# A change to a kernel

A Trainium2 kernel in raw Bass. Each change is traced through the code before it is run; then its result is given, and at the end why.

## The inputs

From the reference program:

~~~python
D_MODEL = 1024
BATCH = 1
SEQ = 256
DEPTH = 1
GRID_W = 64
CTX_LEN = 256
HEAD_DIM = 128
N_Q_HEADS = 8
N_KV_HEADS = 2
Q_PER_KV = N_Q_HEADS // N_KV_HEADS
Q_BLOCK = 128
ROPE_THETA = 10000.0
GLA_HEADS = 4
GLA_DK = D_MODEL // (2 * GLA_HEADS)
GLA_DV = D_MODEL // GLA_HEADS
GLA_GATE_RANK = 16
GLA_GATE_NORM = 16.0
GLA_CHUNK = 64
D_FF = 4 * D_MODEL
EPS = 1e-6
IN_SIZES = (
    N_KV_HEADS * HEAD_DIM,
    N_KV_HEADS * HEAD_DIM,
    GLA_HEADS * GLA_DK,
    GLA_HEADS * GLA_DV,
    GLA_GATE_RANK,
    GLA_GATE_RANK,
    N_Q_HEADS * HEAD_DIM,
    GLA_HEADS * GLA_DK,
    GLA_HEADS * GLA_DV,
    D_MODEL,
    D_MODEL,
)
N_CTX_GROUPS = 6
D_IN = int(sum(IN_SIZES))
IN_OFFSETS = tuple(int(o) for o in np.cumsum(IN_SIZES)[:-1])
CTX_COLS = int(sum(IN_SIZES[:N_CTX_GROUPS]))
N_MIXERS = 2
MLSTM_HEADS = 4
MLSTM_DK = 128
MLSTM_DV = D_MODEL // MLSTM_HEADS
MLSTM_CHUNK = 128
QK_WIDTH = MLSTM_HEADS * MLSTM_DK
V_WIDTH = MLSTM_HEADS * MLSTM_DV
PLE_DIM = 256
def setup_inputs(seed=0):
    out = dict(first_inputs(seed))
    for name, value in second_inputs(seed + 1).items():
        if name != "x":
            out[name + "_2"] = value
    return out
def setup_inputs(seed=0):
    import zlib
    import numpy as np
    out = dict(_drawn_inputs(seed))
    spreads = {}
    factors = {'norm1': 8.0,
     'q_norm': 39.29,
     'k_norm': 37.984,
     'b_gk_fwd': 8.0,
     'w_gk_bwd': 2.804,
     'b_gk_bwd': 8.0,
     'gla_norm': 22.524,
     'norm2': 17.589,
     'norm_ple_2': 200.0,
     'ple_gate_b_2': 200.0,
     'norm_mix_2': 44.96,
     'norm_mlp_2': 8.0,
     'mlstm_head_norm_2': 64.0,
     'p_2': 8.0,
     'mlstm_b_gates_2': 4.643,
     'ple_w_2': 8.0,
     'ple_gate_w_2': 8.0}
    for name, (base, spread) in spreads.items():
        noise = np.random.default_rng([zlib.crc32(name.encode()), seed]).standard_normal(out[name].shape)
        drawn = base * np.exp(spread * noise) if base else spread * noise
        out[name] = jnp.asarray(drawn.astype(out[name].dtype))
    for name, factor in factors.items():
        out[name] = (out[name] * factor).astype(out[name].dtype)
    return out
~~~

## The kernel

This version passes the check below. Parts that the changes do not touch are left out, as marked.

~~~python
from contextlib import ExitStack
import concourse.bass as bass
from concourse import mybir
import numpy as np
F32 = mybir.dt.float32
F32R = mybir.dt.float32r
U8 = mybir.dt.uint8
I32 = mybir.dt.int32
NO_SIGN = 0x7FFFFFFF
ALU = mybir.AluOpType
ACT = mybir.ActivationFunctionType
AX = mybir.AxisListType.X
P = 128
D = 1024
KC = D // P
T = 256
TT = T // P
NC = 512
RAW = 4
EPS = 1e-6
HD = 128
QH, KVH = 8, 2
GH = 4
DV = 256
RANK = 16
QK_SCALE = float(HD) ** -0.5
GATE_NORM = 16.0
FF_STEPS = 8
LEVELS = [128, 64, 32, 16, 8, 4, 2, 1]
LOWEST = -87.0
# ... lines 31 to 37 stand in the diff
FOUR_TILES = ("gv0", "gv1", "kv")
FEATURE_MAJOR = ("gq", "mq", "mk")
# ... lines 40 to 47 left out
SPLIT = MIXER1 + mlp_tiles("a") + MIXER2 + mlp_tiles("b") + TAIL
# ... lines 49 to 56 stand in the diff
    if n == "lr":
        return [("lr", 0)]
    if n == "gk":
        return [("b", 0), ("b", 1), ("a", 2), ("a", 3)]
    if n in FOUR_TILES:
        return [("a", t) for t in range(4)]
    if n in FEATURE_MAJOR:
        return [("b", 0), ("b", 1)]
    if n == "pw":
        return [("p", (t, j)) for j in range(2) for t in range(2)]
    return [("a", 0), ("a", 1)]
N_ATT = QH * TT
N_LVL = len(LEVELS)
PER_HEAD = N_LVL + 1
N_ITEMS = GH * PER_HEAD
# ... lines 72 to 77 stand in the diff
        self.steps, self.sums = steps, []
# ... lines 79 to 82 left out
    def group(self, n, g):
        return [("mm", n, g, q) for q in range(pieces(n, g))]
    def woven(self, n, side=(), ada=None):
        parts = [(g, q) for g in range(len(group_kinds(n))) for q in range(pieces(n, g))]
        rounds, cuts, sums = (((0, 3, 6, 9), (1, 4, 7, 10), ()) if len(parts) == 16 else
                              ((0, 2, 3, 5), (1, 3, 4, 6), ()) if ada is None else
                              ((0, 1, 2, 3), (1, 2, 3, 4), (4, 5, 6, 7)))
        after = SPLIT[SPLIT_AT[n] + 1]
# ... lines 91 to 157 left out
    return out + [m(GH - 1, 3), m(GH - 1, 4)]
# ... lines 159 to 179 stand in the diff
    a, b, c = (round(parts * i) for i in (2, 4, 6))
    p.woven("kv", lv[:a])
# ... lines 182 to 196 left out
    p.sums = []
# ... lines 198 to 206 left out
    last = lambda j, t: ("last", "a", j, t)
# ... lines 208 to 225 left out
    half = lambda i: [("round", e, i), ("cut", e, i)]
# ... lines 227 to 236 left out
    cuts = lambda n, js: [(kind, n, j) for j in js for kind in ("round", "cut")]
# ... lines 238 to 246 left out
PLAN1, PLAN2, PLAN3 = mixer1_plan(), mixer2_plan(), tail_plan()
# ... lines 248 to 256 left out
CUTS1 = [("pw", s[1]) if s[0] == "pcut" else (s[1] if s[0] == "cut" else f"ada{s[1]}", s[2])
         for s in PLAN1 if s[0] in ("cut", "ada", "pcut")]
CUTS = list(CUTS1)
# ... lines 260 to 265 stand in the diff
TURN_AT = {n: i for i, n in enumerate(TURNS)}
SHIFTED = ("n0", "n1", "n2")
# ... lines 268 to 275 stand in the diff
HEADS_OF = {x: [f"{x}{h}" for h in range(GH)] for x in ("gla", "mix")}
STAT_AT = {n: i for i, n in enumerate(["n0", "n1", "k", "q"] + HEADS_OF["gla"] + ["n2", "n3", "mix0", "mix1"]
# ... lines 278 to 282 left out
RES_AT = {"n2": 0, "n3": 4, "n4": 8, "n5": 12, "out": 16}
PIECES = [(t, j) for j in range(2) for t in range(TT)]
OUT_PIECES = [(t, j) for t in range(TT) for j in range(2)]
OUT_HALVES = [(0, NC)], [(0, NC)], [(0, NC)], [(0, NC // 2), (NC // 2, NC)]
QK_BLOCKS = (tuple(zip(range(4), (7, 6, 4, 5))), ((4, 7), (5, 6)))
# ... lines 288 to 294 stand in the diff
            return ctx.enter_context(nc.sbuf_tensor(name, shape, dt))
        def sem(name):
            return ctx.enter_context(nc.semaphore(name))
        raw = sb("raw", [P, RAW, 2, NC])
        w_hi = sb("w_hi", [P, 2, 8, NC], F32R)
        w_lo = sb("w_lo", [P, 2, 8, NC], F32R)
        act_hi = sb("act_hi", [P, KC, 2 * T], F32R)
        act_lo = sb("act_lo", [P, KC, 2 * T], F32R)
# ... lines 303 to 307 left out
        res = sb("res", [P, TT, D])
        arena = sb("arena", [P, 16, 1024])
        rows = sb("rows", [P, 2, D])
        cols = sb("cols", [P, N_COLS])
        mods = sb("mods", [P, 48, 2])
        gains = sb("gains", [P, 3, KC])
        rope = sb("rope", [P, TT, 2, HD])
        consts = sb("consts", [P, 6, P])
        lvl_mask = sb("lvl_mask", [P, N_LVL - 1, P], U8)
        stat = sb("stat", [P, 8, 16])
        mg = sb("mg", [P, 10, 16])
        gate_row = sb("gate_row", [P, 16])
# ... lines 320 to 326 stand in the diff
        def slots(first, n=1):
            return arena[:, first:first + n, :].rearrange("p s n -> p (s n)")
        def tiles2(first):
            return slots(first, 2).rearrange("p (t n) -> p t n", t=2)
        x_norm, x_norm2 = tiles2(14), tiles2(2)
        ctx_in = tiles2(10)
        junk = slots(9)
        gv = arena[:, 0:4, :]
        ada_row = slots(2, 2)
# ... lines 336 to 338 left out
        kv = slots(7, 2).rearrange("p (t n) -> p t n", t=4)
# ... lines 340 to 394 left out
        turn_y = slots(12, 2).rearrange("p (b k t) -> p b k t", b=4, t=P)
# ... lines 396 to 399 left out
        def crossed(d, m, w):
# ... lines 401 to 409 stand in the diff
                return mo[:, :, j * NC:(j + 1) * NC]
# ... lines 411 to 423 left out
        raw_in = [sem(f"raw_in{i}") for i in range(RAW)]
        ada_in = [sem(f"ada_in{p}") for p in range(EARLY_UNITS)]
        strips_done = sem("strips_done")
        unit_cut = sem("unit_cut")
# ... lines 428 to 434 stand in the diff
        small_hi_done, small_lo_done = sem("small_hi_done"), sem("small_lo_done")
# ... lines 436 to 438 left out
        silu_sig, silu_ready, mods_ready = sem("silu_sig"), sem("silu_ready"), sem("mods_ready")
        row_out, row_turned = sem("row_out"), sem("row_turned")
        ada_sum_done = sem("ada_sum_done")
        gain_ready = sem("gain_ready")
        sq_act, var_ready, guess_ready = sem("sq_act"), sem("var_ready"), sem("guess_ready")
        norm_ready = sem("norm_ready")
        turned, turn_y_dve, turn_y_act, turn_hi, turn_done = (
            sem("turned"), sem("turn_y_dve"), sem("turn_y_act"), sem("turn_hi"), sem("turn_done"))
# ... lines 447 to 479 left out
        def wait_cut(eng, u):
            eng.wait_ge(unit_cut, u + 1)
# ... lines 482 to 484 left out
        def gain_shift(name):
            return {"n0": (gains[:, 0], mods[:, 0:KC, 0]), "n1": (gains[:, 1], mods[:, 0:KC, 1]),
                    "n2": (gains[:, 2], mods[:, 24:32, 0])}[name]
        def wait_landed(eng, round_, slot):
            eng.wait_ge(raw_in[slot], 16 * round_ + 16)
        def wait_used(eng, n):
            if n[1] == "u":
                eng.wait_ge(hid_done, UP0[n[0]] + 2 * int(n[2:]) + 2)
            elif n[1] == "d":
                eng.wait_ge(down_done, (FF_STEPS - 1) * "ab".index(n[0]) + int(n[2:]) + 1)
            else:
                last = len(group_kinds(n)) - 1
                eng.wait_ge(group_done, GROUP_AT[n, last] + 1)
# ... lines 498 to 515 stand in the diff
                    wait_cut(sp, RAW * i + (first - RAW + s))
                    sp.dma_start(raw[:, s], stream[RAW * i + (first + s)]).then_inc(raw_in[s], 16)
            for u in range(first + rounds * RAW, N_UNITS):
                wait_cut(sp, u - RAW)
                sp.dma_start(raw[:, u % RAW], stream[u]).then_inc(raw_in[u % RAW], 16)
# ... lines 521 to 523 left out
            sp.wait_ge(stored, 32 * TT)
        @block.gpsimd
        def _(pool):
            def cuts(tiles):
                for n in tiles:
                    if CUTS[UNIT_AT[n] - 1][0] not in POOL_CUTS:
# ... lines 530 to 536 stand in the diff
            pool.wait_ge(strips_done, EARLY_UNITS)
            pool.dma_start(consts[:, 1:6], a["consts"][:, 1:6]).then_inc(params_in, 16)
# ... lines 539 to 564 left out
        def _(pe):
# ... lines 566 to 586 left out
            def mm(n, g, q):
# ... lines 588 to 590 left out
                if n in ("pg0", "pg1") and q == 0:
                    pe.wait_ge(res_ready, RES_AT["n5"] + 1 + PIECES.index((i % 4 // 2, i % 2)))
# ... lines 593 to 600 stand in the diff
                    if n == "wba0":
                        pe.wait_ge(ot_lo, QH)
                    if n in ("lr", "pw"):
                        pe.wait_ge(small_lo_done, 2 if n == "lr" else 3)
                base = T if n in RIGHT_HALF else 0
# ... lines 606 to 613 stand in the diff
                    if tile in GT_TILES:
                        last = ada_fin(o, tile)
                    else:
                        pe.wait_ge(ada_sum_done, ADA_ORDER.index(tile) + 1)
# ... lines 618 to 643 left out
                elif kind == "a":
                    for k in (2 * q, 2 * q + 1):
                        if g == 0 and k % 2 == 0:
                            wait_chunks(k)
                        if n == "wo0" and k % 4 == 0:
# ... lines 649 to 666 stand in the diff
                    for k in range(4 * (q % 2), 4 * (q % 2) + 4):
# ... lines 668 to 673 left out
            def turn(name, quarters=range(4)):
                i = TURN_AT[name]
                source = res if name in SCALED_LATER else x_norm2 if name == "n2" else x_norm
                if name == "n3" and quarters[0] == 0:
                    pe.wait_ge(relu_done, UP0["b"])
                for b in quarters:
                    t, half = b % TT, b // TT
                    keep_awake(psum[3 if name == "n1" else 7], AWAKE.get((name, b), 0))
                    if name in SCALED_LATER:
                        pe.wait_ge(res_ready, RES_AT[name] + b + 1)
                        if name == "n4":
# ... lines 685 to 691 stand in the diff
                        last = pe.transpose(psum[4 + b][:, k * P:(k + 1) * P], source[:, t, c:c + P], ident)
                    last.then_inc(turned, 1)
                keep_awake(psum[3 if name == "n1" else 0], AWAKE.get((name, "end", quarters[-1]), 0))
# ... lines 695 to 962 left out
            def m_head(part, h):
# ... lines 964 to 983 left out
                elif part == "c":
# ... lines 985 to 1000 left out
                    for (d, t), parts in terms.items():
                        if t == 0:
                            continue
                        for n, (j, c) in enumerate(parts):
# ... lines 1005 to 1050 stand in the diff
                elif kind == "qkturn":
                    qk_turn(step[1])
# ... lines 1053 to 1073 left out
        def _(act):
            chained = [0]
            def chain(ins):
                chained[0] += 1
                ins.then_inc(act_chain, 1)
                act.wait_ge(act_chain, chained[0])
            def exp_ln_set():
                act.preload_act_table_set("natural_log_exp_and_others")
            def hi_part(o, i):
                return act.activation(o, i, ACT.Copy)
            def split_unit(n, j):
                t, u = SPLIT_AT[n], UNIT[n, j]
                if t >= 2 and SPLIT[t - 2][1:] == "d7":
                    if j % 2 == 0:
                        act.wait_ge(acc_done, 4 * "ab".index(SPLIT[t - 2][0]) + 2 + j)
                elif j == 0 and t >= 2:
                    wait_used(act, SPLIT[t - 2])
                wait_landed(act, u // RAW, u % RAW)
                hi_part(w_hi[:, t % 2, 2 * j:2 * j + 2], raw[:, u % RAW]).then_inc(hi_done, 1)
# ... lines 1093 to 1095 left out
            def evac(n, g):
# ... lines 1097 to 1149 left out
                act.activation(o, i, ACT.Copy, scale=scale).then_inc(evac_act, 1)
            def square_sum(name, source):
# ... lines 1152 to 1158 stand in the diff
                                         ACT.Square, accum_out=stat[:, 4, 2 * t + j:2 * t + j + 1])
# ... lines 1160 to 1184 left out
            def turn(name, quarters=range(4)):
                i, y = TURN_AT[name], turn_y
                half = T if name == "n1" else 0
                for b in quarters:
                    if name in SHIFTED and b % 2 == 0:
                        gain, shift = gain_shift(name)
# ... lines 1191 to 1197 stand in the diff
                                                 scale=gain[:, at:at + 1], bias=shift[:, at:at + 1])
                        ins.then_inc(turn_y_act, 1)
                    wait_block(act, name, b)
                    c = half + (b % TT) * P
                    hi_part(act_hi[:, 4 * (b // TT):4 * (b // TT) + 4, c:c + P], y[:, b]).then_inc(turn_hi, 1)
# ... lines 1203 to 1352 left out
            def m_gates(part):
# ... lines 1354 to 1359 left out
                elif part == 3:
                    act.wait_ge(mg_max, 1)
                    hi_part(mg_cut[0], mg_t[:, 1, :].rearrange("p (d t) -> p d t", d=2)).then_inc(mg_hi, 1)
                    act.wait_ge(mg_md, 1)
                    act.activation(mg[:, 9, :], mg[:, 8, :], ACT.Exp, scale=-1.0).then_inc(mg_em, 1)
            def m_head(part, h):
                if part == "a":
# ... lines 1367 to 1376 stand in the diff
                    evac(step[1], step[2])
# ... lines 1378 to 1387 stand in the diff
                    act.wait_ge(cc_in, 16)
# ... lines 1389 to 1397 stand in the diff
                    hi_part(mg_w[:, :, 0:16], small[:, 256:384].rearrange("p (k n) -> p k n", k=KC)).then_inc(small_hi_done, 1)
                    hi_part(pick_r[0:GH, :], ident[0:GH, 0:GH]).then_inc(pick_ready, 1)
                elif kind == "pload":
                    act.wait_ge(p_loaded, 16)
                    act.wait_ge(small_lo_done, 2)
                    hi_part(small_hi[:, 0:512], p_in).then_inc(small_hi_done, 1)
# ... lines 1404 to 1472 left out
        def _(dve):
            chained = [0]
            def chain(ins):
                chained[0] += 1
                ins.then_inc(dve_chain, 1)
                dve.wait_ge(dve_chain, chained[0])
            def lo_part(o, x, hi):
                return dve.tensor_tensor(o, x, hi.bitcast(F32), ALU.subtract)
            def split_unit(n, j):
                t, u = SPLIT_AT[n], UNIT[n, j]
                s = slice(2 * j, 2 * j + 2)
                if n in POOL_CUTS:
# ... lines 1485 to 1491 stand in the diff
                    split_unit(n, j)
            def ada(tile, j):
# ... lines 1494 to 1533 left out
            def norm_sums(name, source):
                dve.wait_ge(sq_act, SQ_AT[name] + 1)
                pairs = stat[:, 4, 0:4].rearrange("p (t j) -> p t j", t=TT)
                chain(dve.tensor_tensor(stat[:, 4, 0:TT], pairs[:, :, 0], pairs[:, :, 1], ALU.add))
                rstd(name, TT, D)
# ... lines 1539 to 1545 stand in the diff
                if name == "n2":
# ... lines 1547 to 1556 left out
            def turn(name, quarters=range(4)):
                i, y = TURN_AT[name], turn_y
                half = T if name == "n1" else 0
                if name in SHIFTED:
                    gain, shift = gain_shift(name)
                else:
                    at = {"n3": C_MIX, "n4": C_MLP, "n5": C_PLE}[name]
                    gain = cols[:, at:at + KC]
                def lo(b):
                    dve.wait_ge(turn_hi, BLOCK_AT[name, b] + 1)
                    c = half + (b % TT) * P
                    s = slice(4 * (b // TT), 4 * (b // TT) + 4)
                    lo_part(act_lo[:, s, c:c + P], y[:, b], act_hi[:, s, c:c + P]).then_inc(turn_done, 1)
                for b in quarters:
                    if name in SHIFTED and b % 2 == 1:
                        continue
                    dve.wait_ge(turned, 4 * i + b + 1)
                    if name == "n1":
                        dve.wait_ge(turn_done, BLOCK_AT["n0", b] + 1)
                    if name in SHIFTED:
                        for k in range(4):
                            at = 4 * (b // TT) + k
                            ins = dve.tensor_scalar(y[:, b, k], psum[4 + b][:, k * P:(k + 1) * P], gain[:, at:at + 1],
                                                    shift[:, at:at + 1], ALU.mult, ALU.add)
                    else:
                        s = slice(4 * (b // TT), 4 * (b // TT) + 4)
# ... lines 1583 to 1590 stand in the diff
                    if name in SHIFTED:
                        if b > quarters[0]:
                            lo(b - 2)
                            lo(b - 1)
                    elif b > quarters[0]:
                        lo(b - 1)
                if name in SHIFTED:
                    lo(quarters[-1] - 1)
                lo(quarters[-1])
# ... lines 1600 to 1828 left out
            def merge(name, h, part):
# ... lines 1830 to 1856 left out
                elif part == 5:
                    dve.wait_ge(head_hi, n + 1)
                    turned_ = lambda v: v[:, 2 * h:2 * h + 2, T:2 * T].rearrange("p k (t i) -> p t k i", t=TT)
                    lo_part(turned_(act_lo), x.rearrange("p t (k i) -> p t k i", k=2),
                            turned_(act_hi)).then_inc(head_lo, 1)
            def cut_step(tag, up_, i):
# ... lines 1863 to 1869 stand in the diff
                for g in range(2):
                    dve.wait_ge(relu_done, 2 * i + (UP0[tag] + g + 1))
                    dve.tensor_tensor(hid_h[:, g], hid_r[:, g], hid_r[:, g], ALU.mult).then_inc(hsq_done, 1)
                for g in range(2):
# ... lines 1874 to 1876 left out
                    lo_part(act_lo[:, s, T:2 * T], hid_h[:, g].rearrange("p (b t) -> p b t", b=2),
                            act_hi[:, s, T:2 * T]).then_inc(hlo_done, 1)
            def mlp(tag, name):
# ... lines 1880 to 1886 stand in the diff
                    turn(name, (2, 3))
# ... lines 1888 to 2021 left out
            for step in PLAN1 + [("mlp", "a")] + PLAN2 + [("mlp", "b")] + PLAN3:
# ... lines 2023 to 2035 stand in the diff
                elif kind == "early":
                    chain(dve.memset(silu_m[:, :, :], 0.0))
                    dve.wait_ge(silu_sig, 1)
                    dve.tensor_tensor(silu_m[:, :, 0:2], silu_c[:, :, :], silu_e[:, :, :], ALU.mult).then_inc(silu_ready, 1)
                    dve.wait_ge(silu_ready, 1)
                    dve.tensor_copy(silu_c[:, :, :], silu_m[:, :, 0:2])
                elif kind == "prepare":
# ... lines 2043 to 2047 left out
                    dve.tensor_tensor(pick[0:32, :], ident[0:32, 0:16], ident[0:32, 16:32], ALU.add).then_inc(pick_ready, 1)
                    dve.wait_ge(small_lo_done, 2)
# ... lines 2050 to 2070 stand in the diff
                elif kind == "pcut":
# ... lines 2072 to 2122 left out
def shape_constants():
    i, j = np.arange(P)[:, None], np.arange(P)[None, :]
    consts = np.stack([i == j, i < j, i > j, i <= j, i >= j, i >= 0 * j], 1).astype(np.float32)
    masks = np.zeros((P, N_LVL - 1, P), np.float32)
# ... lines 2127 to 2129 left out
    grid, half = 64, HD // 2
    freqs = (10000.0 ** (-np.arange(0, half, 2, dtype=np.float32) / half)).astype(np.float32)
    tok = np.arange(T)
    ang = np.stack([x.astype(np.float32)[:, None] * freqs for x in (tok // grid, tok % grid)], 1)
# ... lines 2134 to 2141 stand in the diff
    def tile(w, rows, columns):
# ... lines 2143 to 2154 left out
    parts = {}
    for n in [f"ada{i}" for i in range(12)] + SPLIT + ["pw"]:
# ... lines 2157 to 2160 left out
        elif n in single:
            parts[n] = tile(single[n][0], 0, single[n][1])
        elif stem in down:
            parts[n] = down_tile(down[stem], NC * int(n[len(stem):]))
# ... lines 2165 to 2171 stand in the diff
    cols = np.concatenate([columns(v) for v in (
# ... lines 2173 to 2175 left out
    lr = w_in[:, LR:LR + 2 * RANK].reshape(KC, P, 2 * RANK).transpose(1, 0, 2).reshape(P, -1)
# ... lines 2177 to 2198 left out
~~~

## The check

Each version is built for the chip and then run in the instruction-level simulator with its race detector on. The run must end, and the outputs must be finite and agree with the reference within bounds. A version can fail by a data race, a semaphore race, a deadlock, NaN or inf, wrong values, a read of memory that it has not written, or a refusal by the build. The simulator fills memory that was never written with NaN and refuses most reads of bytes that still belong to an earlier tile.

## Change 1, to the kernel above

~~~diff
--- before.py
+++ after.py
@@ -31,7 +31,7 @@
 AK, GK, GV, LR, AQ, GQ, GO, GA, GG = 0, 512, 1024, 2048, 2080, 3104, 3616, 4640, 5664
 C_N1, C_N2, C_MIX, C_MLP, C_PLE, C_GLA, C_HEAD, C_ADA = [KC * i for i in range(8)]
 N_COLS = C_ADA + 48
-MIXER1 = ["gk", "gq", "kv", "gv0", "gv1", "aq0", "aq1", "ga0", "go0", "go1", "ga1", "wba0", "wba1", "gg0", "gg1",
+MIXER1 = ["gq", "gk", "kv", "gv0", "gv1", "aq0", "aq1", "ga0", "go0", "go1", "ga1", "wba0", "wba1", "gg0", "gg1",
           "wbg0", "wbg1", "wo0", "wo1"]
 MIXER2 = ["mq", "mk", "mv0", "mo0", "mv1", "mo1", "wmo0", "wmo1"]
 TAIL = ["pg0", "pg1"]
@@ -49,8 +49,8 @@
 UNITS_OF = {n: 4 for n in SPLIT}
 SPLIT_AT = {n: i for i, n in enumerate(SPLIT)}
 SUNIT_AT = {n: sum(UNITS_OF[m] for m in SPLIT[:i]) for i, n in enumerate(SPLIT)}
-EARLY = (0, 2, 1, 3)
 EARLY_UNITS = 16
+RING = (1, 4, 5, 6, 7, 8, 0)
 def group_kinds(n):
     if n.startswith("ada"):
         return [("fin", 0)]
@@ -72,6 +72,8 @@
 LATER = ("evac", "round", "cut", "att", "level", "gate", "log_decay", "decay", "gout", "gevac", "merge", "gstate", "mhead",
          "mgates")
 def pieces(n, g):
+    if n in ("gk", "gq") and group_kinds(n)[g][0] == "b":
+        return 8
     return 4 if group_kinds(n)[g][0] in ("a", "b") else 1
 class Plan:
     def __init__(self, steps):
@@ -159,21 +161,29 @@
 def p_cuts(n):
     return [s for j in range(5) for s in (("round", n, j), ("cut", n, j - 1)) if 0 <= s[2] < 4]
 def mixer1_plan():
-    cuts = lambda n, js: [(kind, n, j) for j in js for kind in ("round", "cut")]
-    p = Plan([("early",), ("norm", "n0"), ("row", 0), ("row", 1), ("mods", 0), ("turn", "n0", (0, 1))] + cuts("gk", (0, 1))
-             + [("mm", "gk", 0, 0), ("row", 2), ("row", 3), ("round", "gk", 2), ("mm", "gk", 0, 1), ("mods", 1),
-                ("mm", "gk", 1, 0), ("mm", "gk", 1, 1), ("turn", "n0", (2, 3)), ("cut", "gk", 2), ("round", "gk", 3),
-                ("cut", "gk", 3), ("norm", "n1"), ("mm", "gk", 0, 2), ("mm", "gk", 0, 3),
-                ("evac", "gk", 0), ("mm", "gk", 1, 2)] + cuts("gq", (0, 1, 2, 3))
-             + [("turn", "n1", (0, 1)), ("mm", "gk", 1, 3), ("evac", "gk", 1), ("mm", "gq", 0, 0), ("mm", "gq", 0, 1),
-                ("turn", "n1", (2, 3)), ("mm", "gq", 0, 2), ("mm", "gq", 0, 3), ("evac", "gq", 0)])
-    p.steps += p.group("gk", 2) + [("evac", "gk", 2), ("prepare",), ("mm", "gk", 3, 0), ("ada", 6, 0), ("mm", "gk", 3, 1),
-                                   ("ada", 6, 1), ("mm", "gk", 3, 2), ("ada", 6, 2), ("mm", "gk", 3, 3), ("evac", "gk", 3),
-                                   ("ada", 6, 3)]
-    p.steps += [("mm", "lr", 0, 0), ("round", "kv", 0), ("cut", "kv", 0), ("evac", "lr", 0), ("round", "kv", 1),
-                ("cut", "kv", 1), ("mm", "gq", 1, 0), ("gate", 0), ("round", "kv", 2), ("mm", "gq", 1, 1), ("log_decay", 0),
-                ("cut", "kv", 2), ("round", "kv", 3), ("mm", "gq", 1, 2), ("cut", "kv", 3), ("mm", "gq", 1, 3),
-                ("evac", "gq", 1)]
+    strip = lambda *units: [("strip", u) for u in units]
+    mm = lambda n, g, q, b: [("mm", n, g, 2 * q + b)]
+    both = lambda n, g, q: mm(n, g, q, 0) + mm(n, g, q, 1)
+    cut = lambda n, j: [("round", n, j), ("cut", n, j)]
+    bring = lambda q: [("row", q), ("columns", q), ("mods", q)]
+    p = Plan([("early",), ("norm", "n0")] + strip(0, 1, 2, 3) + [("flip", 0)] + bring(0) + [("raise", 0)]
+             + cut("gk", 0) + [("lower", 0)] + cut("gq", 0)
+             + both("gk", 0, 0) + strip(4, 5) + [("flip", 1)] + both("gk", 1, 0) + strip(6, 7) + cut("gk", 1)
+             + [("row", 1)] + mm("gq", 0, 0, 0) + [("columns", 1), ("mods", 1), ("raise", 1), ("lower", 1)]
+             + mm("gq", 0, 0, 1) + both("gq", 1, 0) + cut("gq", 1))
+    p.steps += (both("gk", 0, 1) + strip(8, 9) + [("flip", 2)] + both("gk", 1, 1) + strip(10, 11) + cut("gk", 2)
+                + [("row", 2)] + mm("gq", 0, 1, 0) + [("columns", 2), ("mods", 2), ("raise", 2), ("lower", 2)]
+                + mm("gq", 0, 1, 1) + both("gq", 1, 1) + cut("gq", 2))
+    p.steps += (both("gk", 0, 2) + strip(12, 13) + [("flip", 3)] + both("gk", 1, 2) + strip(14) + cut("gk", 3)
+                + mm("gq", 0, 2, 0) + strip(15) + [("row", 3)] + mm("gq", 0, 2, 1)
+                + [("columns", 3), ("mods", 3), ("raise", 3), ("lower", 3)] + both("gq", 1, 2) + cut("gq", 3))
+    p.steps += ([("norm", "n1")] + both("gk", 0, 3) + [("evac", "gk", 0)] + both("gk", 1, 3) + [("evac", "gk", 1)]
+                + [("turn", "n1", (0, 1))] + both("gq", 0, 3) + [("evac", "gq", 0)] + [("turn", "n1", (2, 3))]
+                + both("gq", 1, 3) + [("evac", "gq", 1)])
+    p.steps += p.group("gk", 2) + [("evac", "gk", 2), ("prepare",), ("mm", "lr", 0, 0), ("evac", "lr", 0)] + cut("kv", 0)
+    for q, side in enumerate(([], [("gate", 0)], [], [("log_decay", 0)])):
+        p.steps += [("mm", "gk", 3, q)] + side + (cut("kv", q + 1) if q < 3 else [])
+    p.steps += [("evac", "gk", 3)] + [("ada", 6, j) for j in range(4)]
     p.sums = ["ada6"]
     lv, att = level_steps(), [("att", i) for i in range(N_ATT + 3)]
     parts = len(lv) / 7
@@ -260,6 +270,8 @@
 for _n in SPLIT[SPLIT_AT["au1"]:]:
     CUTS += [("ada11", j) for j in range(4) if _n == "ad7"] + [(_n, j) for j in range(UNITS_OF[_n])]
 UNIT = {u: i for i, u in enumerate(CUTS)}
+_first = [s[1:] for s in PLAN1 if s[0] == "round"][0:8]
+HI_AT = {(n, j): _first.index((n, j)) if n in ("gk", "gq") else SUNIT_AT[n] + j for n in SPLIT for j in range(UNITS_OF[n])}
 UNIT_AT = {n: UNIT[n, 0] for n, j in CUTS}
 N_UNITS = len(CUTS)
 TURNS = ["n0", "n1", "n2", "n3", "n4", "n5"]
@@ -268,8 +280,8 @@
 BLOCKS = [(n, b) for n in ("n0", "n1") for b in range(4)]
 BLOCKS += [(n, b) for n in TURNS[2:] for b in range(4)]
 BLOCK_AT = {k: i for i, k in enumerate(BLOCKS)}
-Y_AT, _y = {}, [0, 0]
-for _n, _b in BLOCKS:
+Y_AT, _y = {}, [4, 4]
+for _n, _b in BLOCKS[4:]:
     _e = 1 if _n in SHIFTED and _b % 2 else 0
     _y[_e] += 1
     Y_AT[_n, _b] = (_e, _y[_e])
@@ -288,7 +300,7 @@
 SCALED_LATER = ("n3", "n4", "n5")
 AWAKE = {}
 UP0 = {"a": 0, "b": 2 * FF_STEPS}
-N_FIRST, N_PARAMS = 3, 9
+N_FIRST, N_PARAMS = 2, 9
 def build(nc, a, out):
     with ExitStack() as ctx:
         def sb(name, shape, dt=F32):
@@ -320,7 +332,6 @@
         silu_c = sb("silu_c", [P, KC, 2])
         silu_e = sb("silu_e", [P, KC, 2])
         silu_m = small[:, 0:256].rearrange("p (k v) -> p k v", k=KC)
-        strips = sb("strips", [P, 2])
         psum = [ctx.enter_context(nc.psum_tensor(f"bank{i}", [P, NC], F32)) for i in range(8)]
         ident, u_strict, l_strict, u_incl, l_incl, ones = (consts[:, i, :] for i in range(6))
         tri_pair = consts[:, 3:5, :]
@@ -401,9 +412,7 @@
             step = T + w if m == 0 else w - T
             return bass.AP(d.tensor, d.offset + m * T, [d.ap[0], [2 * w, T // (2 * w)], [step, 2], [1, w]])
         def early_unit(p):
-            if p in (7, 8):
-                return raw[:, p - 5]
-            return slots((1, 4, 5, 6, 7, 8, 0)[p % 9]).rearrange("p (k n) -> p k n", k=2)
+            return slots(RING[p % len(RING)])
         def gate_of(n):
             j = int(n[2])
             if n[:2] == "mo":
@@ -428,7 +437,8 @@
         hi_done = sem("hi_done")
         masks_ready = sem("masks_ready")
         x_again = sem("x_again")
-        cc_in, x_in, ctx_loaded, first_in = (sem(n) for n in ("cc_in", "x_in", "ctx_loaded", "first_in"))
+        cc_in, first_in = sem("cc_in"), sem("first_in")
+        x_in, ctx_loaded = ([sem(f"{n}{t}") for t in range(TT)] for n in ("x_in", "ctx_loaded"))
         params_in, late_in, p_loaded = sem("params_in"), sem("late_in"), sem("p_loaded")
         pw_hi = sem("pw_hi")
         b_rows_in = sem("b_rows_in")
@@ -498,18 +508,36 @@
         @block.sync
         def _(sp):
             stream = a["stream"]
-            for p in range(EARLY_UNITS):
-                if p >= 9:
-                    sp.wait_ge(strips_done, p - 8)
+            tokens = lambda name: a[name].rearrange("a (t p) n -> p (a t) n", p=P)
+            def early(p):
+                if p >= len(RING):
+                    sp.wait_ge(strips_done, p - len(RING) + 1)
                 sp.dma_start(early_unit(p), a["early"][p]).then_inc(ada_in[p], 16)
-                if p == 7:
-                    for u in (0, 1):
-                        sp.dma_start(raw[:, u], stream[u]).then_inc(raw_in[u], 16)
-            for u in (2, 3):
-                sp.wait_ge(strips_done, u + 6)
-                sp.dma_start(raw[:, u], stream[u]).then_inc(raw_in[u], 16)
-            sp.dma_start(ctx_in, a["ctx"].rearrange("a (t p) n -> p (a t) n", p=P)).then_inc(ctx_loaded, 16)
-            first = RAW
+            def unit(u):
+                if u >= RAW:
+                    wait_cut(sp, u - RAW)
+                sp.dma_start(raw[:, u % RAW], stream[u]).then_inc(raw_in[u % RAW], 16)
+            for t in range(TT):
+                sp.dma_start(res[:, t, :], tokens("x")[:, t]).then_inc(x_in[t], 16)
+            for p in range(4):
+                early(p)
+            for u in range(3):
+                unit(u)
+            for p in range(4, 8):
+                early(p)
+            unit(3)
+            unit(4)
+            for p in range(8, 12):
+                early(p)
+            unit(5)
+            unit(6)
+            for p in range(12, 16):
+                early(p)
+                if p % 2 == 0:
+                    t = p // 2 % 2
+                    sp.dma_start(ctx_in[:, t, :], tokens("ctx")[:, t]).then_inc(ctx_loaded[t], 16)
+            unit(7)
+            first = 2 * RAW
             rounds = (N_UNITS - first) // RAW
             with sp.Fori(0, rounds) as i:
                 for s in range(RAW):
@@ -530,7 +558,7 @@
                         wait_cut(pool, UNIT_AT[n] - 1)
                     for j in range(UNITS_OF[n]):
                         u, at = UNIT_AT[n] + j, slice(2 * j, 2 * j + 2)
-                        pool.wait_ge(hi_done, SUNIT_AT[n] + j + 1)
+                        pool.wait_ge(hi_done, HI_AT[n, j] + 1)
                         pool.tensor_tensor(w_lo[:, SPLIT_AT[n] % 2, at], raw[:, u % RAW],
                                            w_hi[:, SPLIT_AT[n] % 2, at].bitcast(F32), ALU.subtract).then_inc(unit_cut, 1)
             wait_cut(pool, UNIT_AT["gk"] + 3)
@@ -593,8 +621,6 @@
                 elif q == 0 and i >= 4:
                     e, count = EVAC[ORDER[i - 4]]
                     pe.wait_ge(evac_act if e == "act" else evac_dve, count)
-                if (n, g, q) == ("gq", 0, 0):
-                    pe.wait_ge(mods_ready, 2)
                 if n == "gk" and g == 2 and q in (0, 2):
                     pe.wait_ge(turn_done, BLOCK_AT["n1", 1 + q] + 1)
                 if g == 0 and q == 0:
@@ -606,8 +632,10 @@
                 def wait_chunks(k):
                     if n in ("wbg0", "wmo0"):
                         pe.wait_ge(head_lo, k // 2 + (1 if n == "wbg0" else 1 + GH))
-                    if n in ("gk", "mq", "pg0") and k % 4 == 0:
-                        pe.wait_ge(turn_done, BLOCK_AT[{"gk": "n0", "mq": "n3", "pg0": "n5"}[n], 1 + k // 2] + 1)
+                    if n == "gk":
+                        pe.wait_ge(turn_done, BLOCK_AT["n0", k // 2] + 1)
+                    if n in ("mq", "pg0") and k % 4 == 0:
+                        pe.wait_ge(turn_done, BLOCK_AT[{"mq": "n3", "pg0": "n5"}[n], 1 + k // 2] + 1)
                     wait_cut(pe, UNIT[n, k // 2])
                 if kind == "fin":
                     tile = int(n[3:])
@@ -649,18 +677,15 @@
                             pe.wait_ge(y_lo, 2 * (k // 4) + which + 1)
                         last = product(o[:, :], chunk(n, k), acts(k), slice(base + which * P, base + which * P + P),
                                        slice(0, NC), k == 0, k == KC - 1)
-                elif n in ("gk", "mq"):
-                    turns = [(q % 2, k) for k in range(4 * (q // 2), 4 * (q // 2) + 4)]
-                    if (n, g) == ("gk", 0) and q >= 2:
-                        turns = [(b, k) for b in range(2) for k in (2 * q, 2 * q + 1)]
-                    for b, k in turns:
+                elif n in ("gk", "gq", "mq"):
+                    pairs = pieces(n, g) // 2
+                    b = q % 2
+                    for k in range(KC // pairs * (q // 2), KC // pairs * (q // 2 + 1)):
                         c = (2 * which + b) * P
                         if g == 0 and b == 0 and k % 2 == 0:
                             wait_chunks(k)
                         last = product(o[:, b * T:(b + 1) * T], chunk(n, k), acts(k), slice(base, base + T),
                                        slice(c, c + P), k == 0 and b == 0, k == KC - 1, feature_major=True, shared=True)
-                        if (n, g, q, k) == ("gk", 0, 1, 1):
-                            columns(3)
                 else:
                     b = q // 2
                     c = (2 * which + b) * P
@@ -685,7 +710,15 @@
                             pe.wait_ge(head_y, 2 * GH)
                     elif b < TT or name == "n2":
                         pe.wait_ge(norm_ready, TT * i + b + 1)
-                    if i > 0:
+                    if name == "n1":
+                        if b < 2:
+                            pe.wait_ge(turn_y_dve, b + 3)
+                            pe.wait_ge(turn_y_act, b + 3)
+                        elif b == 2:
+                            pe.wait_ge(row_out, 4)
+                        else:
+                            pe.wait_ge(mods_ready, 4)
+                    else:
                         wait_block(pe, TURNS[i - 1], b)
                     for k in range(4):
                         c = (4 * half + k) * P
@@ -1005,46 +1038,50 @@
                             last = pe.matmul(psum[4][:, d * P:(d + 1) * P], m_s[:, j, c:c + P], mv[:, j, h, 0:P],
                                              start=(n == 0), stop=(n == len(parts) - 1))
                     last.then_inc(mh_num, 1)
-            def columns(pos):
-                tile = EARLY[pos]
-                pe.wait_ge(row_out, pos + 1)
+            def strip(p):
+                part, unit = p % 4, early_unit(p).rearrange("p (k n) -> p k n", k=4)
+                half = slice(T * (part % 2), T * (part % 2) + T)
+                if p == 0:
+                    pe.wait_ge(silu_ready, 1)
+                if part == 0 and p > 0:
+                    pe.wait_ge(row_out, p // 4)
+                pe.wait_ge(ada_in[p], 16)
+                for k in range(4):
+                    last = pe.matmul(psum[6][32 * k:32 * k + 32, half], silu_m[:, 4 * (part // 2) + k, :], unit[:, k, :],
+                                     start=(part == 0), stop=(part >= 2), skip_group_check=True)
+                last.then_inc(strips_done, 1)
+            def flip(q):
+                if q == 0:
+                    pe.wait_ge(first_in, 16 * N_FIRST)
+                    pe.wait_ge(norm_ready, TT)
+                if q >= 2:
+                    pe.wait_ge(turn_y_dve, q - 1)
+                    pe.wait_ge(turn_y_act, q - 1)
+                for c in range(2):
+                    for t in range(TT):
+                        at = c * T + t * P
+                        last = pe.transpose(psum[4 + q % 2][:, at:at + P], x_norm[:, t, (2 * q + c) * P:(2 * q + c + 1) * P],
+                                            ident)
+                last.then_inc(turned, 1)
+            def columns(q):
+                pe.wait_ge(row_out, q + 1)
+                if q > 0:
+                    pe.wait_ge(mods_ready, q)
                 for b in range(4):
-                    c = 4 * tile + b
-                    last = pe.matmul(psum[2 * (pos // 2)][:, 2 * c:2 * c + 2], ada_row[:, c * P:(c + 1) * P], strips[:, :],
-                                     start=True, stop=True)
-                if pos % 2 == 1:
-                    last.then_inc(row_turned, 1)
-            def early():
-                pe.wait_ge(silu_ready, 1)
-                for p in range(EARLY_UNITS):
-                    pos, part = p // 4, p % 4
-                    pe.wait_ge(ada_in[p], 16)
-                    for k in range(2):
-                        strip = 32 * (2 * (part % 2) + k)
-                        last = pe.matmul(psum[pos][strip:strip + 32, :], silu_m[:, 2 * part + k, :],
-                                         early_unit(p)[:, k, :], start=(part < 2), stop=(part >= 2))
-                    last.then_inc(strips_done, 1)
-                    if p == 6:
-                        pe.wait_ge(first_in, 16 * N_FIRST)
-                        columns(0)
-                    if p == 7:
-                        turn("n0", (0, 1))
-                        columns(1)
-                        turn("n0", (2, 3))
-                    if p == 12:
-                        columns(2)
-                    if p == 13:
-                        pe.wait_ge(mods_ready, 1)
-                        mm("gk", 0, 0)
+                    c = q * NC + b * P
+                    last = pe.transpose(psum[7][:, b * P:(b + 1) * P], ada_row[:, c:c + P], ident)
+                last.then_inc(row_turned, 1)
             for step in PLAN1 + [("mlp", "a")] + PLAN2 + [("mlp", "b")] + PLAN3:
                 kind = step[0]
-                if kind == "mm" and step[1:] != ("gk", 0, 0):
+                if kind == "mm":
                     mm(*step[1:])
-                elif kind == "early":
-                    early()
+                elif kind == "strip":
+                    strip(step[1])
+                elif kind == "flip":
+                    flip(step[1])
                 elif kind == "columns":
                     columns(step[1])
-                elif kind == "turn" and step[1] != "n0":
+                elif kind == "turn":
                     turn(*step[1:])
                 elif kind == "last":
                     last_down(*step[1:])
@@ -1152,7 +1189,9 @@
                 i = SQ_AT[name]
                 if i > 0:
                     act.wait_ge(var_ready, STAT_AT[name])
-                for n, (t, j) in enumerate(PIECES):
+                for n, (t, j) in enumerate(PIECES if name in RES_AT else OUT_PIECES):
+                    if name not in RES_AT:
+                        act.wait_ge((ctx_loaded if name == "n1" else x_in)[t], 16)
                     if name in RES_AT:
                         act.wait_ge(res_ready, RES_AT[name] + n + 1)
                     ins = act.activation(junk[:, n % 2 * NC:(n % 2 + 1) * NC], source[:, t, j * NC:(j + 1) * NC],
@@ -1191,7 +1230,7 @@
                         act.wait_ge(turned, 4 * i + b + 2)
                         if name == "n1":
                             act.wait_ge(turn_done, BLOCK_AT["n0", b + 1] + 1)
-                        act.wait_ge(gain_ready, {"n0": 1, "n1": 2, "n2": 5}[name] + (b if name != "n2" else 0))
+                        act.wait_ge(gain_ready, {"n1": 8, "n2": 9}[name])
                         for k in range(4):
                             at = 4 * (b // TT) + k
                             ins = act.activation(y[:, b + 1, k], psum[5 + b][:, k * P:(k + 1) * P], ACT.Identity,
@@ -1367,10 +1406,8 @@
                     act.wait_ge(mh_arg, h + 1)
                     act.activation(m_d, m_d, ACT.Exp, scale=-1.0).then_inc(mh_exp, 1)
             act.dma_start(silu_c[:, :, :], a["cc"]).then_inc(cc_in, 16)
-            act.dma_start(res[:, :, :], a["x"].rearrange("a (t p) n -> p (a t) n", p=P)).then_inc(x_in, 16)
             act.dma_start(consts[:, 0], a["consts"][:, 0]).then_inc(first_in, 16)
             act.dma_start(cols[:, :], a["cols"]).then_inc(first_in, 16)
-            act.dma_start(strips[:, :], a["strips"]).then_inc(first_in, 16)
             for step in PLAN1 + [("mlp", "a")] + PLAN2 + [("mlp", "b")] + PLAN3:
                 kind = step[0]
                 if kind == "evac":
@@ -1378,10 +1415,6 @@
                 elif kind == "round":
                     split_unit(step[1], step[2])
                 elif kind == "norm":
-                    if step[1] == "n0":
-                        act.wait_ge(x_in, 16)
-                    if step[1] == "n1":
-                        act.wait_ge(ctx_loaded, 16)
                     square_sum(step[1], ctx_in if step[1] == "n1" else res)
                     guess(step[1], TT)
                 elif kind == "early":
@@ -1389,9 +1422,20 @@
                     act.activation(silu_e[:, :, :], silu_c[:, :, :], ACT.Sigmoid).then_inc(silu_sig, 1)
                     exp_ln_set()
                 elif kind == "row":
-                    pos, tile = step[1], EARLY[step[1]]
-                    act.wait_ge(strips_done, 4 * pos + 4)
-                    act.activation(ada_row[:, tile * NC:(tile + 1) * NC], psum[pos][:, :], ACT.Copy).then_inc(row_out, 1)
+                    q = step[1]
+                    act.wait_ge(strips_done, 4 * q + 4)
+                    act.activation(ada_row[:, q * NC:(q + 1) * NC], psum[6][:, :], ACT.Copy).then_inc(row_out, 1)
+                elif kind == "raise":
+                    q = step[1]
+                    gain, shift = gain_shift("n0")
+                    act.wait_ge(turned, q + 1)
+                    act.wait_ge(gain_ready, 2 * q + 1)
+                    act.activation(turn_y[:, q].rearrange("p k t -> p (k t)")[:, T:2 * T], psum[4 + q % 2][:, T:2 * T],
+                                   ACT.Identity, scale=gain[:, 2 * q + 1:2 * q + 2],
+                                   bias=shift[:, 2 * q + 1:2 * q + 2]).then_inc(turn_y_act, 1)
+                    act.wait_ge(turn_y_act, q + 1)
+                    act.wait_ge(turn_y_dve, q + 1)
+                    hi_part(act_hi[:, 2 * q:2 * q + 2, 0:T], turn_y[:, q].rearrange("p (c h) t -> p c (h t)", c=2)).then_inc(turn_hi, 1)
                 elif kind == "prepare":
                     act.wait_ge(params_in, 16 * N_PARAMS)
                     hi_part(lr_w[:, :, 0:32], small[:, 0:256].rearrange("p (k n) -> p k n", k=KC)).then_inc(small_hi_done, 1)
@@ -1485,7 +1529,7 @@
                     return
                 if CUTS[u - 1][0] in POOL_CUTS:
                     wait_cut(dve, u - 1)
-                dve.wait_ge(hi_done, SUNIT_AT[n] + j + 1)
+                dve.wait_ge(hi_done, HI_AT[n, j] + 1)
                 lo_part(w_lo[:, t % 2, s], raw[:, u % RAW], w_hi[:, t % 2, s]).then_inc(unit_cut, 1)
             def split(n):
                 for j in range(UNITS_OF[n]):
@@ -1539,7 +1583,8 @@
             def norm(name, source):
                 if name == "n1":
                     dve.wait_ge(turned, 4)
-                    dve.wait_ge(ctx_loaded, 16)
+                    for t in range(TT):
+                        dve.wait_ge(ctx_loaded[t], 16)
                 norm_sums(name, source)
                 if name in SCALED_LATER:
                     return
@@ -1583,8 +1628,6 @@
                         src = psum[4 + b][:, :].rearrange("p (k t) -> p k t", k=4)
                         ins = dve.tensor_tensor(y[:, b], src, gain[:, s].unsqueeze(2).broadcast_to([P, 4, P]), ALU.mult)
                     ins.then_inc(turn_y_dve, 1)
-                    if name == "n0" and b == 2:
-                        split_unit("gk", 2)
                     if name == "n2" and b == 0:
                         norm_quarter(2)
                         norm_quarter(3)
@@ -1863,7 +1906,7 @@
                 n = tag + ("u2" if up_ else "d1")
                 for j in range(4):
                     s = slice(2 * j, 2 * j + 2)
-                    dve.wait_ge(hi_done, 8 * i + (SUNIT_AT[n] + j + 1))
+                    dve.wait_ge(hi_done, 8 * i + (HI_AT[n, j] + 1))
                     lo_part(w_lo[:, SPLIT_AT[n] % 2, s], raw[:, UNIT[n, j] % RAW],
                             w_hi[:, SPLIT_AT[n] % 2, s]).then_inc(unit_cut, 1)
             def hidden(tag, i, c):
@@ -1880,7 +1923,7 @@
                 if tag == "a":
                     dve.scalar_tensor_tensor(out=gains[:, 2], in0=mods[:, 32:40, 0], scalar=1.0,
                                              in1=cols[:, C_N2:C_N2 + KC], op0=ALU.add, op1=ALU.mult).then_inc(gain_ready, 1)
-                    dve.wait_ge(gain_ready, 5)
+                    dve.wait_ge(gain_ready, 9)
                 if name in SCALED_LATER:
                     split_unit("bu0", 2)
                     split_unit("bu0", 3)
@@ -2023,13 +2066,14 @@
                 kind = step[0]
                 if kind == "evac":
                     evac(step[1], step[2])
-                elif kind == "cut" and step[1:] != ("gk", 2):
+                elif kind == "cut":
                     split_unit(step[1], step[2])
                 elif kind == "ada":
                     ada(step[1], step[2])
                 elif kind == "norm":
                     if step[1] == "n0":
-                        dve.wait_ge(x_in, 16)
+                        for t in range(TT):
+                            dve.wait_ge(x_in[t], 16)
                     norm(step[1], ctx_in if step[1] == "n1" else res)
                     if step[1] == "n3":
                         mixer_scales()
@@ -2050,21 +2094,34 @@
                     dve.wait_ge(params_in, 16 * N_PARAMS)
                     dve.tensor_copy(lvl_mask[:, :, :], mask_in).then_inc(masks_ready, 1)
                 elif kind == "mods":
-                    half = step[1]
-                    at = slice(4 * half, 4 * half + 4)
-                    if half == 0:
+                    q = step[1]
+                    at = slice(2 * q, 2 * q + 2)
+                    if q == 0:
                         dve.wait_ge(first_in, 16 * N_FIRST)
-                    dve.wait_ge(row_turned, half + 1)
+                    dve.wait_ge(row_turned, q + 1)
+                    sums = stat[:, 7, 8:16].rearrange("p (a c v) -> p a c v", a=2, c=2)
+                    chain(dve.tensor_reduce(stat[:, 7, 8:16].rearrange("p (b v) -> p b v", b=4),
+                                            psum[7][:, :].rearrange("p (b s r) -> p b r s", b=4, s=4)[:, :, 0:2, :], AX, ALU.add))
                     bias = cols[:, C_ADA:C_ADA + 16].rearrange("p (a c) -> p a c", a=2)[:, :, at]
-                    sums = psum[2 * half][:, 0:32].rearrange("p (a c v) -> p a c v", a=2, v=2)[:, :, at, :]
                     dve.tensor_tensor(mods[:, 0:16, :].rearrange("p (a c) v -> p a c v", a=2)[:, :, at, :], sums,
-                                      bias.unsqueeze(3).broadcast_to([P, 2, 4, 2]), ALU.add).then_inc(mods_ready, 1)
-                    dve.wait_ge(mods_ready, half + 1)
+                                      bias.unsqueeze(3).broadcast_to([P, 2, 2, 2]), ALU.add).then_inc(mods_ready, 1)
+                    dve.wait_ge(mods_ready, q + 1)
                     for v in range(2):
-                        dve.scalar_tensor_tensor(out=gains[:, v, at], in0=mods[:, KC + 4 * half:KC + 4 * half + 4, v],
-                                                 scalar=1.0, in1=cols[:, C_N1 + 4 * half:C_N1 + 4 * half + 4],
+                        dve.scalar_tensor_tensor(out=gains[:, v, at], in0=mods[:, KC + 2 * q:KC + 2 * q + 2, v],
+                                                 scalar=1.0, in1=cols[:, C_N1 + 2 * q:C_N1 + 2 * q + 2],
                                                  op0=ALU.add, op1=ALU.mult).then_inc(gain_ready, 1)
-                    dve.wait_ge(gain_ready, 2 * half + 2)
+                    dve.wait_ge(gain_ready, 2 * q + 2)
+                elif kind == "raise":
+                    q = step[1]
+                    gain, shift = gain_shift("n0")
+                    dve.wait_ge(turned, q + 1)
+                    dve.tensor_scalar(turn_y[:, q].rearrange("p k t -> p (k t)")[:, 0:T], psum[4 + q % 2][:, 0:T],
+                                      gain[:, 2 * q:2 * q + 1], shift[:, 2 * q:2 * q + 1], ALU.mult, ALU.add).then_inc(turn_y_dve, 1)
+                elif kind == "lower":
+                    q = step[1]
+                    dve.wait_ge(turn_hi, q + 1)
+                    lo_part(act_lo[:, 2 * q:2 * q + 2, 0:T], turn_y[:, q].rearrange("p (c h) t -> p c (h t)", c=2),
+                            act_hi[:, 2 * q:2 * q + 2, 0:T]).then_inc(turn_done, 1)
                 elif kind == "pload":
                     dve.wait_ge(small_hi_done, 3)
                     lo_part(small_lo[:, 0:512], p_in, small_hi[:, 0:512]).then_inc(small_lo_done, 1)
@@ -2134,8 +2191,7 @@
     cos, sin = np.cos(ang).astype(np.float32), np.sin(ang).astype(np.float32)
     rope = np.stack([np.stack([cos, cos], 2).reshape(T, HD), np.stack([-sin, sin], 2).reshape(T, HD)], 1)
     rope = rope.reshape(TT, P, 2, HD).transpose(1, 0, 2, 3)
-    strips = (np.arange(P)[:, None] % 32 == np.arange(2)[None, :]).astype(np.float32)
-    return {"consts": consts, "strips": strips, "lvl_mask": masks, "rope": np.ascontiguousarray(rope),
+    return {"consts": consts, "lvl_mask": masks, "rope": np.ascontiguousarray(rope),
             "ones_row": np.ones((1, 512), np.float32)}
 def laid_out(inp):
     w_in, m_in = inp["w_in"][0], inp["mlstm_w_in_2"][0]
@@ -2165,7 +2221,12 @@
         else:
             parts[n] = tile(several[stem][0], 0, several[stem][1] + NC * int(n[len(stem):]))
     units = [parts[n][j] for n, j in CUTS]
-    early = [parts[f"ada{i}"][j] for i in EARLY for j in range(4)]
+    early = []
+    for q in range(4):
+        for rows in (0, NC):
+            for c in (T * q, D + T * q):
+                w = inp["w_ada"][0][rows:rows + NC, c:c + T].reshape(4, P, T).transpose(1, 0, 2)
+                early.append(w.reshape(P, 4 * T))
     def columns(v):
         return v.reshape(-1, P).T
     gla_norm = np.tile(inp["gla_norm"][0], GH)
~~~

### Trace

1. Hunks in order.
- `MIXER1`: gq is index 0, gk index 1, so their halves of `w_hi`/`w_lo` swap.
- `EARLY` goes; `RING` is 7 arena slots. `pieces` gives 8 for gk/gq "b" groups.
- `mixer1_plan`: strips, flips, rows, columns, mods, raise and lower per quarter, interleaved with gk/gq.
- `HI_AT` maps units to `hi_done`; `Y_AT` starts at [4, 4]; `N_FIRST` is 2; the `strips` tensor goes.
- `early_unit`; `x_in` and `ctx_loaded` become lists; SP load order changes, `first = 8`.
- Pool and DVE waits use `HI_AT`. PE `mm`: waits and piece loops.
- PE `turn` n1 waits; new `strip` (bank 6), `flip` (banks 4/5), `columns` (bank 7).
- ACT `square_sum`, `row`, `raise`; DVE `mods`, `raise`, `lower`; `gain_ready` ends at 9.
- Host: `strips` removed, `early` repacked.

2. Strip arithmetic. Host order per q is rows 0 / cols T*q, rows 0 / cols D+T*q, then rows 512 for the same two. So part 0 and 2 form half 0, part 1 and 3 half 1, and `silu_m[:, 4 * (part // 2) + k, :]` takes row chunks 0..3 then 4..7. Does part 1 without start accumulate stale data? `start=(part == 0)` clears the bits over the whole bank in quadrant 32k, so cols 256..511 are overwritten by part 1, then parts 2 and 3 add. This is what the Trainium skill states on its PSUM page. All 128 partitions are written, because `silu_m` is 32 columns with zeros beyond 2.

3. Columns and mods. Transposing 128 columns of `ada_row` gives 128 columns (s, r), s=4 strips, r=32. `"p (b s r) -> p b r s"` with r 0:2 reduced over s gives 4 blocks × 2. Blocks 0,1 are shift chunks 2q, 2q+1 and blocks 2,3 scale chunks, matching `(a c v)` and `at = slice(2q, 2q+2)`. Output is 8 floats in `stat[:, 7, 8:16]`; the reduce is chained before the add reads it. Other uses of that row are in left-out lines.

4. Bank 6 and 7 reuse. Row q waits `strips_done` 4q+4; strip 4 waits `row_out` 1, strip 12 waits 3. Columns q waits `mods_ready` q, posted after the reduce of q-1. Both close.

5. Ring. p=7 reuses slot 1 and waits `strips_done` 1 (strip 0 read it). p=15 reuses slot 1 and waits 9 (strip 8). Slots 0,1,4..8 miss `ada_row` (2,3), junk (9), ctx (10,11), turn_y (12,13) and x_norm (14,15). Matmuls finish in order per the TensorE page, so a count names its strip.

6. SP order. Cuts are gk0, gq0, gk1, gq1, gk2, gq2, gk3, gq3 as units 0..7. Unit 4 waits `unit_cut` 1, unit 5 waits 2, unit 6 waits 3, unit 7 waits 4. Can unit 6 hold back early 12 in a cycle? It needs gk1 cut, and its round needs only unit 2; DVE reaches it after gq0's cut. It needs no strip after 7. Early 12 waits strips 6. No cycle. `first = 8`: trip 0 waits `wait_cut(4 + s)`, loads unit 8 + s; right. Each raw slot's previous DMA is consumed before reuse, so its semaphore has one DMA in flight.

7. `hi_done`. Eight rounds in plan order give indices 0..7; gq1 waits 4. kv0 has `SUNIT_AT` 8, waits 9. kv goes to half 0 after `wait_used` on gq; gv0 goes to half 1 after gk's last group. Good.

8. PE pieces. gk group 0: q=0 is b=0, k 0..1; q=1 is b=1, same k; q=7 is b=1, k 6..7. Start only at k=0, b=0; b=1 finds clear bits. `wait_chunks` runs at every even k of b=0: k=6 waits `turn_done` 4 and unit 6. gq follows gk on the same queue and waits its own units. mq has 4 pieces, pairs=2, giving the former ranges. The removed `mods_ready` 2 wait guarded bank 2, formerly column output; columns now use bank 7.

9. Engine order, quarter 0. DVE: mods 0, raise 0, cut gk0, lower 0, cut gq0. ACT: row 0, raise 0, round gk0, round gq0. PE: strips, flip 0, columns 0, mm. ACT's raise waits `turn_y_dve` 1, issued by DVE without needing that hi part. Quarter 3: DVE cuts gk3 before mods 3; PE's gq 0 2 needs unit 5, cut earlier. Closes without a cycle.

10. Raise data. Flip writes c*T + t*P; DVE takes cols 0:256 with gain 2q, ACT 256:512 with gain 2q+1. `gain_ready` 2q+1 is the v=0 gain, and its op followed the wait on `mods_ready`. Hi part waits both halves; lower waits `turn_hi` q+1. Flip 2 waits both counts at 1 (bank 4's readers), flip 3 at 2.

11. Do DVE and ACT touch one bank together in raise? Both read `psum[4 + q % 2]`, disjoint columns, both after `turned` q+1, with nothing between them. The PSUM page says a ScalarE read with a VectorE read of one bank × quadrant collides on the chip. No byte is written, so no value is unordered; the check is a simulator with a race detector, and whether it counts two reads is not shown. This stays an open risk.

12. n1. `Y_AT` n1: b0 (0,5), b1 (1,5), b2 (0,6), b3 (1,6); four raises per engine come first, so counts fit. PE b=0 waits 3 on both (raise 2, bank 4), b=1 waits 4 (bank 5), b=2 `row_out` 4 (bank 6), b=3 `mods_ready` 4 (bank 7). DVE's norm n1 waits `turned` 4 before rewriting x_norm; n1 turns wait `turn_done` of n0 per block. ACT waits `gain_ready` 8, n2 waits 9: 4 × 2 + 1.

13. Loads. `square_sum` waits `x_in[t]` or `ctx_loaded[t]`; ctx t=0 goes at p=12, t=1 at p=14. `first_in` has two DMAs, `N_FIRST` 2, waited at 32 by flip 0 and mods 0.

14. Pool start. `wait_cut(pool, UNIT_AT["gk"] + 3)` now means gq1, before mods 3; formerly it followed mods 1. The printed consequence is a load of consts 1:6 after 16 strips, and `silu_m` is no longer read then. Destinations of the other loads, if any follow, are left out; one in the second half of slot 3 would race with row 3, which no printed line shows.

15. Weighing. Counts, ring, bits and orders all close. The riskiest new access is the pair of raise reads in one bank; its data is ordered by `turned` before and by the flip q+2 waits after. Next is the weakened Pool wait. No certain fault is found, so the forecast is a pass, with a bank conflict as the main alternative.

Verdict before the run: it passes the check (chance of passing: 66 in 100).

### Result

The version failed with a data race.

~~~text
PsumBankConflict: PSUM bank conflict (core 0): DVE READ(bank4) and the earlier Activation READ(bank4) both use PSUM bank 4, partitions 0-31, and nothing orders them: the earlier instruction is Activation instruction #12 and engine DVE is only synchronized with Activation instructions through #11.
Prior Instruction I-4613 : ACT Activation wait:S[gain_ready]>=1 out=[dt.float32@arena_set+12544:[[16384, 128], [1, 256]]] in=[dt.float32@bank4_set+256:[[512, 128], [1, 256]], dt.float32@mods_set+2:[[96, 128], [2, 1]], dt.float32@gains_set+1:[[24, 128], [1, 1]], 0] func=ActivationFunctionType.Identity  update:S[turn_y_act]++1
Current Instruction I-6094 : DVE TensorScalarPtr wait:S[turned]>=1 out=[dt.float32@arena_set+12288:[[16384, 128], [1, 256]]] in=[dt.float32@bank4_set:[[512, 128], [1, 256]], dt.float32@gains_set:[[24, 128], [1, 1]], dt.float32@mods_set:[[96, 128], [2, 1]]] op0=AluOpType.mult reverse0=False op1=AluOpType.add reverse1=False apply_transpose=False is_tensor_scalar_addr=False is_scalar_tensor_tensor=False is_tensor_tensor_scan=False negate_second_output=False  update:S[turn_y_dve]++1
~~~

## Trying a fix

Step 11 found this: the DVE READ of bank 4 columns 0 to 255 and Activation #12's READ of columns 256 to 511 are raise 0's two halves, both gated by `turned`. DVE is synchronized only through #11, so the reads need an order.

~~~diff
--- before.py
+++ after.py
@@ -1430,4 +1430,5 @@
                     gain, shift = gain_shift("n0")
                     act.wait_ge(turned, q + 1)
+                    act.wait_ge(turn_y_dve, q + 1)
                     act.wait_ge(gain_ready, 2 * q + 1)
                     act.activation(turn_y[:, q].rearrange("p k t -> p (k t)")[:, T:2 * T], psum[4 + q % 2][:, T:2 * T],
@@ -1435,5 +1436,4 @@
                                    bias=shift[:, 2 * q + 1:2 * q + 2]).then_inc(turn_y_act, 1)
                     act.wait_ge(turn_y_act, q + 1)
-                    act.wait_ge(turn_y_dve, q + 1)
                     hi_part(act_hi[:, 2 * q:2 * q + 2, 0:T], turn_y[:, q].rearrange("p (c h) t -> p c (h t)", c=2)).then_inc(turn_hi, 1)
                 elif kind == "prepare":
~~~

With the wait on `turn_y_dve` moved ahead of the activation, ACT reads the bank only after DVE's read completes, in all four quarters. DVE's raise q needs `turned` and its own gains, never ACT's raise q, so no cycle arises, and counts stay as they were. The remaining risk is a second fault that this early stop hid, such as the Pool loads that now start sooner or another use of the `stat` row; a pass is more likely. Chance of passing: 75 in 100.

The patched version passed the check.

The run confirms that ordering the two reads clears the message and that no other fault shows in the check; the patched version was not run on a chip. It cures the fault and gives up the overlap of the two raise halves in each quarter. DVE waiting for `turn_y_act` instead would also order them. The forecast's Pool loads and `stat` uses were guesses at left-out lines.

## Why change 1 failed

The Trainium skill's PSUM page gives the rule: two engines on one bank × quadrant need an order, reads against reads included. Before the change, `turn` gave DVE `psum[4 + b]` and ACT `psum[5 + b]`.

A chip could be harmed wherever the two reads overlap in time: that page measured such pairs as a `PSUM_COLLISION` on 20 of 20 executes, mostly with wrong data. This kernel on a chip was not run.

The trace in hindsight. Step 11 found the exact pair and left it as an open risk: "No byte is written, so no value is unordered", and "whether it counts two reads is not shown". The first is false as a ground for safety, since the PSUM page says colliding readers mostly get wrong data. The second was true of the text before the run, but it was no ground for a pass. The printed waits already showed nothing ordering the reads.

Step 15 then claimed that "orders all close" and that the data is ordered by `turned` before and by later flips. Those waits order PE against each reader, not ACT against DVE.

The weakened Pool wait of step 14 stands unchanged in the patched version, which passed the check. Step 5 names a wrong slot: `RING[15 % 7]` is slot 4, so p=15 reuses slot 4, which strip 8 read, and it is p=14 that reuses slot 1. Its wait of 9 is right, so the slip did no harm.

To carry over. When a change lets two engines touch one PSUM bank × quadrant, even in disjoint columns, look for waits that order the two accesses against each other, directly or through a third engine; a shared wait on the producer does not order them, and two reads of one bank × quadrant count as a conflict.
